# A change to a kernel

A Trainium2 kernel in raw Bass for eight cores. Each change is traced through the code before it is run; then its result is given, and at the end why.

## The inputs

From the reference program:

~~~python
D_MODEL = 1024
BATCH = 8
SEQ = 4096
DEPTH = 1
GLA_HEADS = 4
GLA_DK = 128
GLA_DV = 256
GLA_QK_W = GLA_HEADS * GLA_DK
GLA_V_W = GLA_HEADS * GLA_DV
GATE_RANK = 16
GATE_NORM = 16.0
CHUNK = 64
CONV_W = 1024
CONV_WIDTH = 3
MIX_W = GLA_V_W + CONV_W
SPLITS = [GLA_QK_W, GLA_QK_W, GLA_V_W, GLA_V_W, GATE_RANK, GATE_RANK,
          CONV_W, CONV_W, CONV_W, CONV_W]
IN_W = sum(SPLITS)
EPS = 1e-6
def setup_inputs(seed: int = 0) -> dict:
    key = jax.random.key(seed)
    ks = jax.random.split(key, 14)
    nrm = lambda k_, shp, sc: jax.random.normal(k_, shp, jnp.float32) * sc
    return {
        "x": nrm(ks[0], (BATCH, SEQ, D_MODEL), 1.0),
        "norm_g": 1.0 + nrm(ks[1], (DEPTH, D_MODEL), 0.02),
        "w_in": nrm(ks[2], (DEPTH, D_MODEL, IN_W), D_MODEL ** -0.5),
        "w_gk_f": nrm(ks[3], (DEPTH, GATE_RANK, GLA_QK_W), GATE_RANK ** -0.5),
        "b_gk_f": nrm(ks[4], (DEPTH, GLA_QK_W), 0.1),
        "w_gk_b": nrm(ks[5], (DEPTH, GATE_RANK, GLA_QK_W), GATE_RANK ** -0.5),
        "b_gk_b": nrm(ks[6], (DEPTH, GLA_QK_W), 0.1),
        "gla_norm_g": 1.0 + nrm(ks[7], (DEPTH, GLA_DV), 0.02),
        "conv_w": nrm(ks[8], (DEPTH, CONV_WIDTH, CONV_W), CONV_WIDTH ** -0.5),
        "conv_b": nrm(ks[9], (DEPTH, CONV_W), 0.02),
        "w_out": nrm(ks[10], (DEPTH, MIX_W, D_MODEL), MIX_W ** -0.5),
        "final_g": 1.0 + nrm(ks[11], (D_MODEL,), 0.02),
    }
~~~

## The kernel

This version passes the check below. Parts that the changes do not touch are left out, as marked.

~~~python
import numpy as np
from contextlib import ExitStack
import concourse.bass as bass
import concourse.mybir as mybir
from concourse.bass_utils import run_bass_kernel_spmd
F32 = mybir.dt.float32
BF16 = mybir.dt.bfloat16
I16 = mybir.dt.int16
AF = mybir.ActivationFunctionType
ALU = mybir.AluOpType
D = 1024
KC = 8
NH = 4
IN_W = 7200
EPS = 1e-6
OQ, OK_, OV, OZA, OLR, OB, OC, OH, OZC = 0, 512, 1024, 2048, 3072, 3104, 4128, 5152, 6176
QSCALE = 128.0 ** -0.5
CONV_OFF = (OH, OC, OZC, OB)
NCOL = 50
CONV_BANK = (2, 3, 0, 1)
SCALE_AT = (18, 19, 21, 22, 24, 25, 27, 28)
def build(S=4096):
    NT = S // 128
    NG = S // 512
    UNITS = KC * NG
    U_END = (2 * NG, 4 * NG, 6 * NG, 8 * NG)
    nc = bass.Bass("TRN2", target_bir_lowering=False, dynamic_dma_scratch_size=8192)
    x_d = nc.dram_tensor("x", [S, D], F32, kind="ExternalInput").ap()
    cols_d = nc.dram_tensor("cols", [128, NCOL], F32, kind="ExternalInput").ap()
    w_cv_d = nc.dram_tensor("w_cv", [KC, 128, 4, KC * 128], F32, kind="ExternalInput").ap()
    w_hd_d = nc.dram_tensor("w_hd", [NH, 128, KC, 768], F32, kind="ExternalInput").ap()
    w_lr_d = nc.dram_tensor("w_lr", [128, KC * 32], F32, kind="ExternalInput").ap()
    w_gk_f_d = nc.dram_tensor("w_gk_f", [16, 512], F32, kind="ExternalInput").ap()
    w_gk_b_d = nc.dram_tensor("w_gk_b", [16, 512], F32, kind="ExternalInput").ap()
    w_out_d = nc.dram_tensor("w_out", [2048, D], F32, kind="ExternalInput").ap()
    final_g_d = nc.dram_tensor("final_g", [D], F32, kind="ExternalInput").ap()
    out_d = nc.dram_tensor("out", [S, D], F32, kind="ExternalOutput").ap()
    yT_d = nc.dram_tensor("yT_scratch", [16, 128, S], BF16, kind="Internal").ap()
    wos_d = nc.dram_tensor("wos_scratch", [128, 8, D], BF16, kind="Internal").ap()
    t2_d = nc.dram_tensor("t2_scratch", [NH, NG, 128, 1024], F32, kind="Internal").ap()
    w_out_v = w_out_d.rearrange("(c p) d -> p c d", p=128)
    yT_v = yT_d.rearrange("c p s -> p c s")
    def unit_at(i):
        if i < 2 * NG:
            return i % 2, i // 2
        return i // NG, i % NG
    def unit_of(c, g):
        return 2 * g + c if c < 2 else c * NG + g
    def unit_before(i):
        return i - (2 if i < 2 * NG else 1)
    def summed_with(i):
        g = unit_at(i)[1]
        return ([unit_before(i)] if g else []) + ([i] if g == NG - 1 else [])
    sum_order = [j for i in range(UNITS) for j in summed_with(i)]
    sum_no = {j: k for k, j in enumerate(sum_order)}
# ... lines 56 to 67 left out
    def number(bank, key):
        fills[bank] += 1
        fill_no[key] = (bank, fills[bank])
    def first_part(h, n):
        lo, hi = 4 * U_END[h], 4 * U_END[h + 1]
        if n < 0:
            return lo
        return min(hi, lo + 2 + n * (hi - lo - 2) // (NT - 1))
# ... lines 76 to 117 left out
    with ExitStack() as st:
        def sb(name, shape, dt, stack=st, side=None):
            return stack.enter_context(nc.sbuf_tensor(name, shape, dt, side=side))
        def sem(name):
            return st.enter_context(nc.semaphore(name))
        ps = st.enter_context(nc.psum_tensor("ps", [128, 8, 512], F32))
        psh = ps.bitcast(BF16)
        ident = sb("ident", [128, 128], BF16, side="right")
# ... lines 126 to 128 left out
        gcol, gngc, bgk = cols[:, 0:8], cols[:, 8:10], cols[:, 10:18]
        cw, cb = cols[:, 18:42], cols[:, 42:50]
# ... lines 131 to 137 left out
        junk_o = sb("junk_o", [128, 256], BF16, side="right")
        T = [sb("T%d" % i, [128, 256], F32, side="right") for i in range(2)]
        with ExitStack() as p1:
            gexp = sb("gexp", [128, KC, 128], F32, p1, "right")
            junk_x = sb("junk_x", [128, D], BF16, p1, "right")
            xt = [sb("xt%d" % i, [128, D], F32, p1, "right") for i in range(6)]
            xn = [sb("xn%d" % i, [128, D], BF16, p1, "right") for i in range(4)]
# ... lines 145 to 164 left out
        t2r = [sb("t2r%d" % i, [128, 4, 256], F32) for i in range(2)]
# ... lines 166 to 168 left out
        with ExitStack() as pr:
            sp = sb("sp", [128, 2, 512], F32, pr)
            cum = sb("cum", [128, 2, 512], F32, pr)
            E = sb("E", [128, 2, 512], F32, pr)
# ... lines 173 to 179 left out
            yc = [sb("yc%d" % i, [128, 512], BF16, pf) for i in range(2)]
            sf = [sb("sf%d" % i, [128, 256], BF16, pf) for i in range(4)]
            ytok = [sb("ytok%d" % i, [128, 256], BF16, pf) for i in range(4)]
        with ExitStack() as py:
            y3 = sb("y3", [128, 2, S], BF16, py)
        wob = r4[1].bitcast(BF16)
        def wo_at(c):
            return (4, 0, 12, 8)[c // 4] + c % 4
        full_s = [sem("bank%d_filled" % b) for b in range(8)]
        free_s = [sem("bank%d_evacuated" % b) for b in range(8)]
        s_cst, s_ld, s_wg, s_wlr = sem("const_set"), sem("const_loaded"), sem("wg_loaded"), sem("wlr_loaded")
        s_nb, s_gexp = sem("nbias_done"), sem("gexp_done")
        s_x = [sem("x_loaded%d" % i) for i in range(6)]
        s_ss, s_ln, s_rstd = sem("sumsq_done"), sem("ln_done"), sem("rstd_done")
        s_xa, s_xd = sem("xn_left_done"), sem("xn_right_done")
        s_wc = [[sem("wc%d_%d_loaded" % (i, j)) for j in range(4)] for i in range(2)]
        s_whd = sem("whd_loaded")
        s_sgz, s_halo = sem("sgz_steps"), sem("halo_done")
        s_ta, s_tb, s_tc, s_yc = sem("tap1_done"), sem("tap0_done"), sem("tap2_done"), sem("yc_done")
# ... lines 199 to 212 left out
        s_out = [sem("out_stored%d" % i) for i in range(3)]
        def full(key):
            bank, no = fill_no[key]
            return full_s[bank], no
        def free(key):
            bank, no = fill_no[key]
            return free_s[bank], no
        def stat_cols(i):
            o = 4 * (i % 16)
            return stat[:, o:o + 1], stat[:, o + 1:o + 2], stat[:, o + 2:o + 3]
        def tile_cols(t):
            o = 4 * (t % 4)
            return stat_t[:, o:o + 1], stat_t[:, o + 1:o + 2], stat_t[:, o + 2:o + 3]
        def odd_states(h, n):
            return h * (NT // 2 - 1) + (NT - 1 - n) // 2 + 1
        def group_of(r):
            return NG - 1 - r % NG
        with nc.Block() as block:
            @block.tensor
            def _(e):
                def before(key):
                    bank, no = fill_no[key]
                    if no > 1:
                        e.wait_ge(free_s[bank], no - 1)
                    return bank
                def conv_part(p):
                    i, part = divmod(p, 4)
                    c, g = unit_at(i)
                    b = before(("conv", p))
                    if g == 0:
                        e.wait_ge(s_wc[c % 2][part], 16 * (c // 2 + 1))
                    if c == 0 and part == 0:
                        e.wait_ge(*free(("x", 4 * g + 2)))
                        e.wait_ge(*free(("x", 4 * g + 3)))
                    for k in range(KC):
                        ins = e.matmul(ps[:, b, :], lhsT=wc[c % 2][:, part, k, :], rhs=hT[:, g, k, :],
                                       start=(k == 0), stop=(k == KC - 1))
                    ins.then_inc(full_s[b], 1)
                def lowrank(g):
                    b = before(("lr", g))
                    if g == 0:
                        e.wait_ge(s_wlr, 16)
                    e.wait_ge(*free(("x", 4 * g + 2)))
                    e.wait_ge(*free(("x", 4 * g + 3)))
                    for k in range(KC):
                        ins = e.matmul(ps[0:32, b, :], lhsT=wlr[:, k, :], rhs=hT[:, g, k, :], start=(k == 0), stop=(k == KC - 1))
                    ins.then_inc(full_s[b], 1)
                e.wait_ge(s_cst, 2)
                for t in range(NT):
                    if t >= 4:
                        if t % 4 == 0:
                            lowrank(t // 4 - 1)
                        conv_part(2 * (t - 4))
                    b = before(("x", t))
                    e.wait_ge(s_xd, t + 1)
                    if t >= 4:
                        e.wait_ge(s_xa, t - 3)
                    for c in range(KC):
                        ins = e.transpose(psh[:, b, c * 128:(c + 1) * 128], xn[t % 4][:, c * 128:(c + 1) * 128], ident[:])
                    ins.then_inc(full_s[b], 1)
                    if t >= 4:
                        conv_part(2 * (t - 4) + 1)
                lowrank(NG - 1)
                for p in range(2 * (NT - 4), 2 * NT):
                    conv_part(p)
# ... lines 278 to 288 left out
                    def q_proj(r):
                        b = before(("q", r))
                        if r % NG == 0:
                            e.wait_ge(s_whd, 16 * KC * (h + 1))
                        for k in range(KC):
                            ins = e.matmul(ps[:, b, :], lhsT=whd[:, k, 0:128], rhs=hT[:, group_of(r), k, :], start=(k == 0), stop=(k == KC - 1))
                        ins.then_inc(full_s[b], 1)
                    def k_proj(r):
                        b = before(("k", r))
                        for k in range(KC):
                            ins = e.matmul(ps[:, b, :], lhsT=whd[:, k, 128:256], rhs=hT[:, group_of(r), k, :], start=(k == 0), stop=(k == KC - 1))
                        ins.then_inc(full_s[b], 1)
# ... lines 301 to 383 left out
                    def fwd_product(n):
                        b = before(("S", h * NT + n))
                        if n == 0:
                            e.wait_ge(*free(("vz_lo", h * NG + NG - 1)))
                        e.matmul(ps[:, b, 0:256], lhsT=ktokf[:, n, :], rhs=v[:, n, :], start=True, stop=True).then_inc(full_s[b], 1)
# ... lines 389 to 435 left out
                EARLY = list(range(8, 16)) + list(range(6))
                LATE = [6, 7]
                def out_late(t, half):
                    e.wait_ge(*free(("Y", 16 * (NH - 1) + t // 2)))
                    out_mm(t, half, LATE)
# ... lines 441 to 461 left out
            def _(e):
                def rms_rstd(i, src, n_elems, junk_ap):
                    ss, lnv, rstd = stat_cols(i)
                    e.activation(out=junk_ap, in_=src, func=AF.Square, accum_out=ss).then_inc(s_ss, 1)
                    e.wait_ge(s_ss, i + 1)
                    e.activation(out=lnv, in_=ss, func=AF.Ln, bias=EPS, scale=1.0 / n_elems).then_inc(s_ln, 1)
                    e.wait_ge(s_ln, i + 1)
                    e.activation(out=rstd, in_=lnv, func=AF.Exp, scale=-0.5).then_inc(s_rstd, 1)
                def conv_part(p):
                    i, part = divmod(p, 4)
                    if part == 0:
                        e.wait_ge(*full(("conv", p)))
                        if i >= 2:
                            e.wait_ge(*free(("conv", 4 * (i - 2) + 1)))
                        e.activation(out=hcs[i % 2][:], in_=ps[:, CONV_BANK[0], :], func=AF.Copy).then_inc(free_s[CONV_BANK[0]], 1)
                    elif part == 2:
                        s = sgz[i % 3]
                        e.wait_ge(*full(("conv", p)))
                        if i >= 3:
                            e.wait_ge(s_yc, sum_no[i - 3] + 1)
                        e.activation(out=s[:], in_=ps[:, CONV_BANK[2], :], func=AF.Exp, scale=-1.0).then_inc(s_sgz, 1)
                        e.wait_ge(s_sgz, 3 * i + 1)
                        e.activation(out=s[:], in_=s[:], func=AF.Ln, bias=1.0, scale=1.0).then_inc(s_sgz, 1)
                        e.wait_ge(s_sgz, 3 * i + 2)
                        e.activation(out=s[:], in_=s[:], func=AF.Exp, scale=-1.0).then_inc(s_sgz, 1)
                def lr_evac(g):
                    e.wait_ge(*full(("lr", g)))
                    e.activation(out=lrT[:, g * 512:(g + 1) * 512], in_=ps[0:32, 6, :], func=AF.Copy).then_inc(free_s[6], 1)
                for t in range(NT):
                    e.wait_ge(s_x[t % 6], 16 * (t // 6 + 1))
                    rms_rstd(t, xt[t % 6][:], D, junk_x[:])
                    if t >= 4:
                        e.wait_ge(*full(("x", t - 4)))
                        e.wait_ge(s_rstd, t + 1)
                        e.activation(out=xn[t % 4][:, 0:512], in_=xt[t % 6][:, 0:512], func=AF.Copy, scale=stat_cols(t)[2]).then_inc(s_xa, 1)
                    if t >= 6:
                        if t % 4 == 2:
                            lr_evac(t // 4 - 1)
                        conv_part(2 * (t - 6))
                        conv_part(2 * (t - 6) + 1)
                for p in range(2 * (NT - 6), 2 * (NT - 4)):
                    conv_part(p)
                lr_evac(NG - 1)
                for p in range(2 * (NT - 4), 2 * NT):
                    conv_part(p)
                e.wait_ge(s_nb, 1)
                def gate_sp(r):
                    h = r // NG
                    e.wait_ge(*full(("gkf", r)))
                    if r % NG == 0:
                        e.wait_ge(*free(("conv", 4 * (U_END[h] - 1) + 1)))
                    if r:
                        e.wait_ge(s_cum, 2 * r)
                    e.activation(out=sp[:, 0, :], in_=ps[:, 0, :], func=AF.Exp, bias=nbias[:, h:h + 1], scale=-1.0).then_inc(free_s[0], 1)
                    e.wait_ge(*full(("gkb", r)))
                    e.activation(out=sp[:, 1, :], in_=ps[:, 1, :], func=AF.Exp, bias=nbias[:, 4 + h:5 + h], scale=-1.0).then_inc(free_s[1], 1)
                    e.wait_ge(*free(("gkf", r)))
                    e.wait_ge(*free(("gkb", r)))
                    e.activation(out=sp[:], in_=sp[:], func=AF.Ln, bias=1.0, scale=1.0).then_inc(s_sp, 1)
                def decays(r):
                    h = r // NG
# ... lines 523 to 544 left out
                def score_copy(which, r):
                    n = 4 * group_of(r) + (2 if which == "A1" else 0)
                    e.wait_ge(*full((which, r)))
                    e.activation(out=attm[:, n:n + 2, :], in_=ps[:, 1, 0:256].rearrange("p (j t) -> p j t", j=2), func=AF.Copy).then_inc(s_att, 1)
                def out_rstd(i):
                    e.wait_ge(*full(("O", i)))
                    rms_rstd(NT + i, ps[:, 4 + i % 2, 0:256], 256, junk_o[:])
# ... lines 552 to 586 left out
                def tile_rstd(t):
                    for half in range(2):
                        e.wait_ge(*free(("out", 2 * t + half)))
                    ss, lnv, rstd = tile_cols(t)
                    e.activation(out=junk_r[:], in_=r4[t % 3][:], func=AF.Square, accum_out=ss).then_inc(s_tss, 1)
                    e.wait_ge(s_tss, t + 1)
                    e.activation(out=lnv, in_=ss, func=AF.Ln, bias=EPS, scale=1.0 / D).then_inc(s_tln, 1)
                    e.wait_ge(s_tln, t + 1)
                    e.activation(out=rstd, in_=lnv, func=AF.Exp, scale=-0.5).then_inc(s_trstd, 1)
                hb = (NH - 1) * NT
                for n in range(5):
# ... lines 598 to 609 left out
            def _(e):
                def conv_part(p):
                    i, part = divmod(p, 4)
                    b = CONV_BANK[part]
                    s = sgz[i % 3]
                    if part:
                        e.wait_ge(*full(("conv", p)))
                    if part == 1:
                        e.wait_ge(*free(("conv", p - 1)))
                        if i >= 3:
                            e.wait_ge(s_tc, sum_no[i - 3] + 1)
                        e.tensor_tensor(out=u[i % 3][:, 1:513], in0=ps[:, b, :], in1=hcs[i % 2][:], op=ALU.mult).then_inc(free_s[b], 1)
                    elif part == 2:
                        e.wait_ge(s_sgz, 3 * i + 3)
                        e.tensor_tensor(out=s[:], in0=ps[:, b, :], in1=s[:], op=ALU.mult).then_inc(free_s[b], 1)
                    elif part == 3:
                        e.wait_ge(*free(("conv", p - 1)))
                        e.tensor_tensor(out=s[:], in0=ps[:, b, :], in1=s[:], op=ALU.mult).then_inc(free_s[b], 1)
                        for j in summed_with(i):
                            conv_taps(j)
                def conv_taps(i):
                    c, no = unit_at(i)[0], sum_no[i]
                    w, t = u[i % 3], t1[no % 2]
                    e.wait_ge(s_ta, no + 1)
                    e.wait_ge(s_halo, halo_no[i])
                    e.scalar_tensor_tensor(out=t[:], in0=w[:, 0:512], scalar=cw[:, c:c + 1], in1=t[:],
                                           op0=ALU.mult, op1=ALU.add).then_inc(s_tb, 1)
                    e.wait_ge(s_tb, no + 1)
                    e.scalar_tensor_tensor(out=t[:], in0=w[:, 2:514], scalar=cw[:, 16 + c:17 + c], in1=t[:],
                                           op0=ALU.mult, op1=ALU.add).then_inc(s_tc, 1)
                e.wait_ge(s_ld, 16)
                e.tensor_scalar(out=nbias[:], in0=bgk, scalar1=-1.0, scalar2=None, op0=ALU.mult).then_inc(s_nb, 1)
                e.wait_ge(s_cst, 3)
                for c in range(KC):
                    e.tensor_scalar(out=gexp[:, c, :], in0=gexp[:, c, :], scalar1=gcol[:, c:c + 1], scalar2=None,
                                    op0=ALU.mult).then_inc(s_gexp, 1)
                e.wait_ge(s_gexp, KC)
                def x_evac(t):
                    e.wait_ge(*full(("x", t)))
                    e.tensor_tensor(out=hT[:, t // 4, :, (t % 4) * 128:(t % 4 + 1) * 128],
                                    in0=psh[:, 4 + t % 2, :].rearrange("p (c t) -> p c t", c=KC),
                                    in1=gexp[:], op=ALU.mult).then_inc(free_s[4 + t % 2], 1)
                for t in range(NT + 2):
                    if t < NT:
                        if t >= 4:
                            e.wait_ge(*full(("x", t - 4)))
                        e.wait_ge(s_rstd, t + 1)
                        left = 512 if t >= 4 else 0
                        e.tensor_scalar(out=xn[t % 4][:, left:D], in0=xt[t % 6][:, left:D], scalar1=stat_cols(t)[2], scalar2=None,
                                        op0=ALU.mult).then_inc(s_xd, 1)
                    if t >= 2:
                        x_evac(t - 2)
                    if t >= 6:
                        conv_part(2 * (t - 6))
                        conv_part(2 * (t - 6) + 1)
                for p in range(2 * (NT - 4), 2 * NT):
                    conv_part(p)
                def scans(r):
                    e.wait_ge(s_sp, r + 1)
                    if r % NG == 0:
                        e.wait_ge(s_tc, U_END[r // NG])
                    if r:
                        e.wait_ge(s_Ei, r)
                    e.tensor_tensor_scan(out=cum[:, 0, :], data0=rm[:], data1=sp[:, 0, :], initial=0.0,
                                         op0=ALU.mult, op1=ALU.add).then_inc(s_cum, 1)
                    e.tensor_tensor_scan(out=cum[:, 1, ::-1], data0=rm[:], data1=sp[:, 1, ::-1], initial=0.0,
                                         op0=ALU.mult, op1=ALU.add).then_inc(s_cum, 1)
                def q_decays(r):
                    tok = slice(group_of(r) * 512, (group_of(r) + 1) * 512)
                    e.wait_ge(*full(("q", r)))
                    e.wait_ge(s_E, r + 1)
                    e.scalar_tensor_tensor(out=qf[:, tok], in0=ps[:, 2, :], scalar=QSCALE, in1=E[:, 0, :], op0=ALU.mult, op1=ALU.mult)
                    e.scalar_tensor_tensor(out=qb[:, tok], in0=ps[:, 2, :], scalar=QSCALE, in1=E[:, 1, :],
                                           op0=ALU.mult, op1=ALU.mult).then_inc(free_s[2], 1)
                def k_decays(r):
                    e.wait_ge(*full(("k", r)))
                    e.wait_ge(s_Ei, r + 1)
                    e.tensor_tensor(out=kf[:], in0=ps[:, 3, :], in1=Ei[:, 0, :], op=ALU.mult)
                    e.tensor_tensor(out=kb[:], in0=ps[:, 3, :], in1=Ei[:, 1, :], op=ALU.mult).then_inc(free_s[3], 1)
                def key_copies(r):
                    g = group_of(r)
                    e.wait_ge(*full(("T", r)))
                    e.tensor_copy(out=ktokb[:], in_=psh[:, 0, 0:512].rearrange("p (j d) -> p j d", j=4))
                    e.tensor_copy(out=ktokf[:, 4 * g:4 * g + 4, :],
                                  in_=psh[:, 0, 512:1024].rearrange("p (j d) -> p j d", j=4)).then_inc(free_s[0], 1)
                def score_merge(which, r):
                    n = 4 * group_of(r) + (2 if which == "A1" else 0)
                    e.wait_ge(s_att, 2 * r + (2 if which == "A1" else 1))
                    e.copy_predicated(out=attm[:, n:n + 2, :], mask=pmask[:].bitcast(I16),
                                      data=ps[:, 1, 256:512].rearrange("p (j t) -> p j t", j=2)).then_inc(free_s[1], 1)
                def z_gate(which, r):
                    g = group_of(r)
                    b, j = (4, 2) if which == "vz_hi" else (6, 0)
                    i = 2 * r + (0 if which == "vz_hi" else 1)
                    e.wait_ge(s_sg, 3 * i + 3)
                    if which == "vz_hi" and g < NG - 2:
                        e.wait_ge(s_t2st[g % 2], 16 * (3 * (r // NG) + (NG - 1 - g) // 2))
                    e.tensor_tensor(out=t2r[g % 2][:, j:j + 2, :], in0=ps[:, b:b + 2, 256:512], in1=sg[i % 2][:], op=ALU.mult).then_inc(free_s[b], 1)
                def bwd_states(which, r):
                    h, g = r // NG, group_of(r)
                    n0 = 4 * g + (3 if which == "S_hi" else 1)
                    e.wait_ge(*full((which, r)))
                    e.wait_ge(s_D, 2 * (r + 1))
                    for j in range(2):
# ... lines 714 to 728 left out
                        else:
                            e.wait_ge(*free(("S_hi", r) if which == "S_lo" else ("S_lo", r - 1)))
                        e.scalar_tensor_tensor(out=T[n % 2][:], in0=T[(n + 1) % 2][:], scalar=Dall[:, 1, n + 1:n + 2],
                                               in1=src, op0=ALU.mult, op1=ALU.add).then_inc(last, 1)
                def y_evac(m):
                    h, m1 = divmod(m, 16)
                    g = m1 // 2
                    i = h * NG + g
                    e.wait_ge(*full(("Y", m)))
                    src = psh[:, 6, 0:512].rearrange("p (j t) -> p j t", j=2)
                    if h == NH - 1:
                        e.tensor_copy(out=y3[:, :, m1 * 256:(m1 + 1) * 256], in_=src).then_inc(free_s[6], 1)
                    else:
                        if m1 % 2 == 0 and i >= 2:
                            e.wait_ge(s_yst[i % 2], 16 * (i // 2))
                        e.tensor_copy(out=ystg[i % 2][:, :, (m1 % 2) * 256:(m1 % 2 + 1) * 256], in_=src).then_inc(free_s[6], 1)
                def fwd_state(h, n):
                    i = h * NT + n
                    e.wait_ge(*full(("S", i)))
                    if n == 0:
                        e.wait_ge(s_sbs, (NT - 1) * (h + 1))
                        e.tensor_copy(out=T[0][:], in_=ps[:, 7, 0:256]).then_inc(free_s[7], 1)
                        return
                    if n >= 2:
                        e.wait_ge(s_sf, h * (NT - 1) + n - 1)
                    e.wait_ge(*free(("S", i - 1)))
                    e.scalar_tensor_tensor(out=T[n % 2][:], in0=T[(n + 1) % 2][:], scalar=Dall[:, 0, n - 1:n],
                                           in1=ps[:, 7, 0:256], op0=ALU.mult, op1=ALU.add).then_inc(free_s[7], 1)
                def y_gate(i):
                    h, n = divmod(i, NT)
                    g = n // 4
                    e.wait_ge(s_rstd, NT + i + 1)
                    if n % 4 == 0 and g >= 2:
                        e.wait_ge(s_t2ld[g % 2], 16 * (3 * h + g // 2))
                    if i >= 4:
                        e.wait_ge(*full(("Y", (i - 4) // 2)))
                    e.scalar_tensor_tensor(out=ytok[i % 4][:], in0=ps[:, 4 + i % 2, 0:256], scalar=stat_cols(NT + i)[2],
                                           in1=t2r[g % 2][:, n % 4, :], op0=ALU.mult, op1=ALU.mult).then_inc(free_s[4 + i % 2], 1)
                e.wait_ge(s_cst, 9)
                for h in range(NH):
                    r0 = h * NG
                    if h:
# ... lines 771 to 808 left out
                def slot(n):
                    if n < NT - 1:
                        fwd_state(NH - 1, n)
                    if n:
                        y_gate((NH - 1) * NT + n - 1)
                    if n % 2 == 0 and n >= 4:
                        y_evac(16 * (NH - 1) + (n - 4) // 2)
# ... lines 816 to 824 left out
                def final(t):
                    e.wait_ge(s_trstd, t + 1)
                    if t == 0:
                        e.wait_ge(s_fg, 16)
                    r = r4[t % 3]
                    e.scalar_tensor_tensor(out=r[:], in0=r[:], scalar=tile_cols(t)[2], in1=fg[:],
                                           op0=ALU.mult, op1=ALU.mult).then_inc(s_fin, 1)
# ... lines 832 to 856 left out
            def _(e):
                e.memset(ident[:], 0.0).then_inc(s_cst, 1)
                e.wait_ge(s_cst, 1)
                e.affine_select(out=ident[:], in_=ident[:], compare_op=ALU.not_equal, fill=1.0, base=0,
                                pattern=[[-1, 128]], channel_multiplier=1).then_inc(s_cst, 1)
                e.dma_start(out=wlr[:].rearrange("p k r -> p (k r)"), in_=w_lr_d).then_inc(s_wlr, 16)
                e.memset(gexp[:], 1.0).then_inc(s_cst, 1)
                def load_wc(c, part):
                    if c >= 2:
                        e.wait_ge(*full(("conv", 4 * unit_of(c - 2, NG - 1) + part)))
                    e.dma_start(out=wc[c % 2][:, part, :, :].rearrange("p k c -> p (k c)"), in_=w_cv_d[c, :, part, :]
                                ).then_inc(s_wc[c % 2][part], 16)
                def load_whd(h, k):
                    if h and k == 0:
                        e.wait_ge(*full(("vz_lo", h * NG - 1)))
                    e.dma_start(out=whd[:, k, :], in_=w_hd_d[h, :, k, :]).then_inc(s_whd, 16)
                e.wait_ge(s_x[2], 16)
                for part in range(4):
                    load_wc(0, part)
                e.memset(wg[:], 0.0).then_inc(s_cst, 1)
                e.memset(rm[:], 1.0).then_inc(s_cst, 1)
                e.memset(pmask[:], 1.0).then_inc(s_cst, 1)
                e.wait_ge(s_x[5], 16)
                for part in range(4):
                    load_wc(1, part)
                e.wait_ge(s_cst, 6)
                e.memset(rm[:, 0:512:128], 0.0).then_inc(s_cst, 1)
                for j in range(2):
                    e.affine_select(out=pmask[:, j, :], in_=pmask[:, j, :], compare_op=ALU.is_gt, fill=0.0, base=0,
                                    pattern=[[-1, 128]], channel_multiplier=1).then_inc(s_cst, 1)
                e.dma_start(out=wg[0:16, 0, :], in_=w_gk_f_d).then_inc(s_wg, 16)
                e.dma_start(out=wg[16:32, 1, :], in_=w_gk_b_d).then_inc(s_wg, 16)
                def conv_part(p):
                    i, part = divmod(p, 4)
                    c, g = unit_at(i)
                    if part == 1:
                        e.wait_ge(*free(("conv", p)))
                        w = u[i % 3]
                        if g:
                            prev = u[unit_before(i) % 3]
                            e.tensor_copy(out=w[:, 0:1], in_=prev[:, 512:513]).then_inc(s_halo, 1)
                            e.tensor_copy(out=prev[:, 513:514], in_=w[:, 1:2]).then_inc(s_halo, 1)
                        else:
                            e.memset(w[:, 0:1], 0.0).then_inc(s_halo, 1)
                        if g == NG - 1:
                            e.memset(w[:, 513:514], 0.0).then_inc(s_halo, 1)
                        for j in summed_with(i):
                            no = sum_no[j]
                            if no >= 2:
                                e.wait_ge(s_yc, no - 1)
                            e.tensor_scalar(out=t1[no % 2][:], in0=u[j % 3][:, 1:513], scalar1=cw[:, 8 + c:9 + c],
                                            scalar2=cb[:, c:c + 1], op0=ALU.mult, op1=ALU.add).then_inc(s_ta, 1)
                    elif part == 3:
                        for j in summed_with(i):
                            conv_end(j)
                def conv_end(i):
                    no = sum_no[i]
                    e.wait_ge(s_tc, no + 1)
                    if no >= 2:
                        e.wait_ge(s_ycst[no % 2], 16 * (no // 2))
                    e.tensor_tensor(out=yc[no % 2][:], in0=t1[no % 2][:], in1=sgz[i % 3][:], op=ALU.mult).then_inc(s_yc, 1)
                e.wait_ge(s_ld, 16)
                for p in range(4 * U_END[0]):
                    if p >= 16 and p % 4 == 0 and p < 16 + 4 * KC:
# ... lines 921 to 924 left out
                def decay_ends(r):
                    g = group_of(r)
                    e.wait_ge(s_E, r + 1)
                    e.tensor_copy(out=Dall[:, 0, 4 * g:4 * g + 4], in_=E[:, 0, 127:512:128]).then_inc(s_D, 1)
                    e.tensor_copy(out=Dall[:, 1, 4 * g:4 * g + 4], in_=E[:, 1, 0:512:128]).then_inc(s_D, 1)
                def bwd_casts(which, r):
# ... lines 931 to 933 left out
                    for n in (n0, n0 - 1):
# ... lines 935 to 940 left out
                        e.tensor_scalar(out=sbs[:, n - 1, :], in0=T[n % 2][:], scalar1=Dall[:, 1, n:n + 1], scalar2=None,
                                        op0=ALU.mult).then_inc(s_sbs, 1)
                def fwd_cast(h, n):
                    i = h * NT + n
                    e.wait_ge(*free(("S", i)))
                    if n >= 3:
                        e.wait_ge(*full(("O", i - 3)))
                    e.tensor_scalar(out=sf[(n + 1) % 4][:], in0=T[n % 2][:], scalar1=Dall[:, 0, n:n + 1], scalar2=None,
                                    op0=ALU.mult).then_inc(s_sf, 1)
                def load_wo(j):
                    e.wait_ge(*full(("vz_lo", (NH - 1) * NG + j)))
                    c = 8 + 4 * j
                    e.dma_start(out=wo[:, wo_at(c):wo_at(c) + 4, :], in_=w_out_v[:, c:c + 4, :]).then_inc(s_wol[2 + j], 16)
# ... lines 954 to 981 left out
                def store_out(t):
                    e.wait_ge(s_fin, t + 1)
                    e.dma_start(out=out_d[t * 128:(t + 1) * 128, :], in_=r4[t % 3][:]).then_inc(s_out[t % 3], 16)
# ... lines 985 to 999 left out
            def _(e):
                def load_x(t):
                    if t >= 6:
                        e.wait_ge(s_xd, t - 5)
                    if t >= 10:
                        e.wait_ge(s_xa, t - 9)
                    e.dma_start(out=xt[t % 6][:], in_=x_d[t * 128:(t + 1) * 128, :]).then_inc(s_x[t % 6], 16)
                for t in range(2):
                    load_x(t)
                e.dma_start(out=cols[:], in_=cols_d).then_inc(s_ld, 16)
                def store_yc(i):
                    c, g = unit_at(i)
                    no = sum_no[i]
                    e.wait_ge(s_yc, no + 1)
                    e.dma_start(out=yT_v[:, 8 + c, g * 512:(g + 1) * 512], in_=yc[no % 2][:]).then_inc(s_ycst[no % 2], 16)
                def store_after(p):
                    i, part = divmod(p, 4)
                    if part == 3:
                        for j in summed_with(i):
                            store_yc(j)
                for t in range(2, NT):
                    load_x(t)
                    if t >= 10:
                        store_after(2 * (t - 10))
                        store_after(2 * (t - 10) + 1)
                for p in range(2 * (NT - 10), 2 * NT):
                    store_after(p)
                def store_t2(r):
                    h, g = r // NG, group_of(r)
                    e.wait_ge(*free(("vz_hi", r)))
                    e.wait_ge(*free(("vz_lo", r)))
                    e.dma_start(out=t2_d[h, g], in_=t2r[g % 2][:].rearrange("p t v -> p (t v)")).then_inc(s_t2st[g % 2], 16)
                def load_t2(h, g):
                    for j2 in range(2):
                        e.wait_ge(*free(("O", h * NT + 4 * (g - 2) + 2 + j2)))
                    e.wait_ge(s_t2st[g % 2], 48 * (h + 1))
                    e.dma_start(out=t2r[g % 2][:].rearrange("p t v -> p (t v)"), in_=t2_d[h, g]).then_inc(s_t2ld[g % 2], 16)
                def store_y(m):
                    h, g = m // 16, m % 16 // 2
                    i = h * NG + g
                    e.wait_ge(*free(("Y", m)))
                    e.dma_start(out=yT_v[:, 2 * h:2 * h + 2, g * 512:(g + 1) * 512], in_=ystg[i % 2][:]).then_inc(s_yst[i % 2], 16)
                def stage_w_out(c):
                    if c == 0:
                        for part in range(4):
                            e.wait_ge(*full(("conv", 4 * unit_of(KC - 2, NG - 1) + part)))
                    else:
                        e.wait_ge(s_wos, c)
                    e.dma_start(out=r4[0][:], in_=w_out_v[:, c, :]).then_inc(s_wst, 16)
                def keep_w_out(c):
                    e.wait_ge(s_wos, c + 1)
                    e.dma_start(out=wos_d[:, c, :], in_=wob[:, (c % 2) * D:(c % 2 + 1) * D]).then_inc(s_wost[c % 2], 16)
                def load_wo(j):
                    e.wait_ge(*full(("vz_lo", (NH - 1) * NG + 2 + j)))
                    for i in range(2):
                        e.wait_ge(s_wost[i], 64)
                    e.dma_start(out=wo[:, wo_at(4 * j):wo_at(4 * j) + 4, :], in_=wos_d[:, 4 * j:4 * j + 4, :]).then_inc(s_wol[j], 16)
# ... lines 1057 to 1068 left out
                def load_x4(t):
                    if t >= 3:
                        for half in range(2):
                            e.wait_ge(*free(("out", 2 * (t - 3) + half)))
                    e.dma_start(out=x4[t % 3][:], in_=x_d[t * 128:(t + 1) * 128, :]).then_inc(s_x4[t % 3], 16)
# ... lines 1074 to 1118 left out
_NC_CACHE = {}
def kernel(x, norm_g, w_in, w_gk_f, b_gk_f, w_gk_b, b_gk_b, gla_norm_g, conv_w, conv_b, w_out, final_g):
    x = np.asarray(x, dtype=np.float32)
    B, S, _ = x.shape
    if S not in _NC_CACHE:
# ... lines 1124 to 1147 left out
~~~

## The check

Each version is built for the chip and then run in the instruction-level simulator with its race detector on. The run must end, and the outputs must be finite and agree with the reference within bounds. A version can fail by a data race, a semaphore race, a deadlock, NaN or inf, wrong values, a read of memory that it has not written, or a refusal by the build. The simulator fills memory that was never written with NaN and refuses most reads of bytes that still belong to an earlier tile.

## Change 1, to the kernel above

~~~diff
--- before.py
+++ after.py
@@ -40,14 +40,29 @@
     t2_d = nc.dram_tensor("t2_scratch", [NH, NG, 128, 1024], F32, kind="Internal").ap()
     w_out_v = w_out_d.rearrange("(c p) d -> p c d", p=128)
     yT_v = yT_d.rearrange("c p s -> p c s")
+    FIRST = [(0, 0), (0, 1), (1, 0), (1, 1)] + [(c, g) for g in range(2, NG) for c in range(2)]
     def unit_at(i):
-        if i < 2 * NG:
-            return i % 2, i // 2
-        return i // NG, i % NG
+        return FIRST[i] if i < 2 * NG else (i // NG, i % NG)
     def unit_of(c, g):
-        return 2 * g + c if c < 2 else c * NG + g
+        return FIRST.index((c, g)) if c < 2 else c * NG + g
     def unit_before(i):
-        return i - (2 if i < 2 * NG else 1)
+        c, g = unit_at(i)
+        return unit_of(c, g - 1)
+    def ring(i):
+        return i % 4 if i < 2 * NG else i % 3
+    def ring_before(i):
+        for j in range(i - 1, -1, -1):
+            if ring(j) == ring(i):
+                return j
+        return None
+    def parts_at(t):
+        if t < 4:
+            return []
+        if t < 8:
+            return [t - 4]
+        if t < 12:
+            return list(range(4 + 3 * (t - 8), 7 + 3 * (t - 8)))
+        return [16 + 2 * (t - 12), 17 + 2 * (t - 12)]
     def summed_with(i):
         g = unit_at(i)[1]
         return ([unit_before(i)] if g else []) + ([i] if g == NG - 1 else [])
@@ -138,7 +153,6 @@
         junk_o = sb("junk_o", [128, 256], BF16, side="right")
         T = [sb("T%d" % i, [128, 256], F32, side="right") for i in range(2)]
         with ExitStack() as p1:
-            gexp = sb("gexp", [128, KC, 128], F32, p1, "right")
             junk_x = sb("junk_x", [128, D], BF16, p1, "right")
             xt = [sb("xt%d" % i, [128, D], F32, p1, "right") for i in range(6)]
             xn = [sb("xn%d" % i, [128, D], BF16, p1, "right") for i in range(4)]
@@ -180,6 +194,8 @@
             yc = [sb("yc%d" % i, [128, 512], BF16, pf) for i in range(2)]
             sf = [sb("sf%d" % i, [128, 256], BF16, pf) for i in range(4)]
             ytok = [sb("ytok%d" % i, [128, 256], BF16, pf) for i in range(4)]
+        u.append(t2r[0][:].rearrange("p t v -> p (t v)")[:, 0:514])
+        sgz.append(t2r[1][:].rearrange("p t v -> p (t v)")[:, 0:512])
         with ExitStack() as py:
             y3 = sb("y3", [128, 2, S], BF16, py)
         wob = r4[1].bitcast(BF16)
@@ -188,7 +204,7 @@
         full_s = [sem("bank%d_filled" % b) for b in range(8)]
         free_s = [sem("bank%d_evacuated" % b) for b in range(8)]
         s_cst, s_ld, s_wg, s_wlr = sem("const_set"), sem("const_loaded"), sem("wg_loaded"), sem("wlr_loaded")
-        s_nb, s_gexp = sem("nbias_done"), sem("gexp_done")
+        s_nb = sem("nbias_done")
         s_x = [sem("x_loaded%d" % i) for i in range(6)]
         s_ss, s_ln, s_rstd = sem("sumsq_done"), sem("ln_done"), sem("rstd_done")
         s_xa, s_xd = sem("xn_left_done"), sem("xn_right_done")
@@ -262,16 +278,18 @@
                     if t >= 4:
                         if t % 4 == 0:
                             lowrank(t // 4 - 1)
-                        conv_part(2 * (t - 4))
+                    parts = parts_at(t)
+                    for p in parts[:(len(parts) + 1) // 2]:
+                        conv_part(p)
                     b = before(("x", t))
                     e.wait_ge(s_xd, t + 1)
-                    if t >= 4:
-                        e.wait_ge(s_xa, t - 3)
+                    if t >= 3:
+                        e.wait_ge(s_xa, t - 2)
                     for c in range(KC):
                         ins = e.transpose(psh[:, b, c * 128:(c + 1) * 128], xn[t % 4][:, c * 128:(c + 1) * 128], ident[:])
                     ins.then_inc(full_s[b], 1)
-                    if t >= 4:
-                        conv_part(2 * (t - 4) + 1)
+                    for p in parts[(len(parts) + 1) // 2:]:
+                        conv_part(p)
                 lowrank(NG - 1)
                 for p in range(2 * (NT - 4), 2 * NT):
                     conv_part(p)
@@ -475,10 +493,10 @@
                             e.wait_ge(*free(("conv", 4 * (i - 2) + 1)))
                         e.activation(out=hcs[i % 2][:], in_=ps[:, CONV_BANK[0], :], func=AF.Copy).then_inc(free_s[CONV_BANK[0]], 1)
                     elif part == 2:
-                        s = sgz[i % 3]
+                        s = sgz[ring(i)]
                         e.wait_ge(*full(("conv", p)))
-                        if i >= 3:
-                            e.wait_ge(s_yc, sum_no[i - 3] + 1)
+                        if ring_before(i) is not None:
+                            e.wait_ge(s_yc, sum_no[ring_before(i)] + 1)
                         e.activation(out=s[:], in_=ps[:, CONV_BANK[2], :], func=AF.Exp, scale=-1.0).then_inc(s_sgz, 1)
                         e.wait_ge(s_sgz, 3 * i + 1)
                         e.activation(out=s[:], in_=s[:], func=AF.Ln, bias=1.0, scale=1.0).then_inc(s_sgz, 1)
@@ -487,19 +505,22 @@
                 def lr_evac(g):
                     e.wait_ge(*full(("lr", g)))
                     e.activation(out=lrT[:, g * 512:(g + 1) * 512], in_=ps[0:32, 6, :], func=AF.Copy).then_inc(free_s[6], 1)
+                e.wait_ge(s_cst, 2)
+                e.activation(out=junk_o[:, 0:128], in_=ident[:], func=AF.Square)
                 for t in range(NT):
                     e.wait_ge(s_x[t % 6], 16 * (t // 6 + 1))
                     rms_rstd(t, xt[t % 6][:], D, junk_x[:])
-                    if t >= 4:
-                        e.wait_ge(*full(("x", t - 4)))
+                    if t >= 3:
+                        if t >= 4:
+                            e.wait_ge(*full(("x", t - 4)))
                         e.wait_ge(s_rstd, t + 1)
                         e.activation(out=xn[t % 4][:, 0:512], in_=xt[t % 6][:, 0:512], func=AF.Copy, scale=stat_cols(t)[2]).then_inc(s_xa, 1)
                     if t >= 6:
                         if t % 4 == 2:
                             lr_evac(t // 4 - 1)
-                        conv_part(2 * (t - 6))
-                        conv_part(2 * (t - 6) + 1)
-                for p in range(2 * (NT - 6), 2 * (NT - 4)):
+                        for p in parts_at(t - 2):
+                            conv_part(p)
+                for p in parts_at(NT - 2) + parts_at(NT - 1):
                     conv_part(p)
                 lr_evac(NG - 1)
                 for p in range(2 * (NT - 4), 2 * NT):
@@ -611,14 +632,14 @@
                 def conv_part(p):
                     i, part = divmod(p, 4)
                     b = CONV_BANK[part]
-                    s = sgz[i % 3]
+                    s = sgz[ring(i)]
                     if part:
                         e.wait_ge(*full(("conv", p)))
                     if part == 1:
                         e.wait_ge(*free(("conv", p - 1)))
-                        if i >= 3:
-                            e.wait_ge(s_tc, sum_no[i - 3] + 1)
-                        e.tensor_tensor(out=u[i % 3][:, 1:513], in0=ps[:, b, :], in1=hcs[i % 2][:], op=ALU.mult).then_inc(free_s[b], 1)
+                        if ring_before(i) is not None:
+                            e.wait_ge(s_tc, sum_no[ring_before(i)] + 1)
+                        e.tensor_tensor(out=u[ring(i)][:, 1:513], in0=ps[:, b, :], in1=hcs[i % 2][:], op=ALU.mult).then_inc(free_s[b], 1)
                     elif part == 2:
                         e.wait_ge(s_sgz, 3 * i + 3)
                         e.tensor_tensor(out=s[:], in0=ps[:, b, :], in1=s[:], op=ALU.mult).then_inc(free_s[b], 1)
@@ -629,7 +650,7 @@
                             conv_taps(j)
                 def conv_taps(i):
                     c, no = unit_at(i)[0], sum_no[i]
-                    w, t = u[i % 3], t1[no % 2]
+                    w, t = u[ring(i)], t1[no % 2]
                     e.wait_ge(s_ta, no + 1)
                     e.wait_ge(s_halo, halo_no[i])
                     e.scalar_tensor_tensor(out=t[:], in0=w[:, 0:512], scalar=cw[:, c:c + 1], in1=t[:],
@@ -639,29 +660,30 @@
                                            op0=ALU.mult, op1=ALU.add).then_inc(s_tc, 1)
                 e.wait_ge(s_ld, 16)
                 e.tensor_scalar(out=nbias[:], in0=bgk, scalar1=-1.0, scalar2=None, op0=ALU.mult).then_inc(s_nb, 1)
-                e.wait_ge(s_cst, 3)
-                for c in range(KC):
-                    e.tensor_scalar(out=gexp[:, c, :], in0=gexp[:, c, :], scalar1=gcol[:, c:c + 1], scalar2=None,
-                                    op0=ALU.mult).then_inc(s_gexp, 1)
-                e.wait_ge(s_gexp, KC)
                 def x_evac(t):
                     e.wait_ge(*full(("x", t)))
                     e.tensor_tensor(out=hT[:, t // 4, :, (t % 4) * 128:(t % 4 + 1) * 128],
                                     in0=psh[:, 4 + t % 2, :].rearrange("p (c t) -> p c t", c=KC),
-                                    in1=gexp[:], op=ALU.mult).then_inc(free_s[4 + t % 2], 1)
-                for t in range(NT + 2):
+                                    in1=gcol.unsqueeze(2).to_broadcast([128, KC, 128]), op=ALU.mult).then_inc(free_s[4 + t % 2], 1)
+                def x_scale(t):
+                    if t >= 4:
+                        e.wait_ge(*full(("x", t - 4)))
+                    e.wait_ge(s_rstd, t + 1)
+                    left = 512 if t >= 3 else 0
+                    e.tensor_scalar(out=xn[t % 4][:, left:D], in0=xt[t % 6][:, left:D], scalar1=stat_cols(t)[2], scalar2=None,
+                                    op0=ALU.mult).then_inc(s_xd, 1)
+                for t in (0, 2):
+                    x_scale(t)
+                    x_scale(t + 1)
+                    x_evac(t)
+                    x_evac(t + 1)
+                for t in range(4, NT + 2):
                     if t < NT:
-                        if t >= 4:
-                            e.wait_ge(*full(("x", t - 4)))
-                        e.wait_ge(s_rstd, t + 1)
-                        left = 512 if t >= 4 else 0
-                        e.tensor_scalar(out=xn[t % 4][:, left:D], in0=xt[t % 6][:, left:D], scalar1=stat_cols(t)[2], scalar2=None,
-                                        op0=ALU.mult).then_inc(s_xd, 1)
-                    if t >= 2:
+                        x_scale(t)
+                    if t >= 6:
                         x_evac(t - 2)
-                    if t >= 6:
-                        conv_part(2 * (t - 6))
-                        conv_part(2 * (t - 6) + 1)
+                        for p in parts_at(t - 2):
+                            conv_part(p)
                 for p in range(2 * (NT - 4), 2 * NT):
                     conv_part(p)
                 def scans(r):
@@ -702,6 +724,8 @@
                     b, j = (4, 2) if which == "vz_hi" else (6, 0)
                     i = 2 * r + (0 if which == "vz_hi" else 1)
                     e.wait_ge(s_sg, 3 * i + 3)
+                    if r == 0:
+                        e.wait_ge(s_yc, U_END[0])
                     if which == "vz_hi" and g < NG - 2:
                         e.wait_ge(s_t2st[g % 2], 16 * (3 * (r // NG) + (NG - 1 - g) // 2))
                     e.tensor_tensor(out=t2r[g % 2][:, j:j + 2, :], in0=ps[:, b:b + 2, 256:512], in1=sg[i % 2][:], op=ALU.mult).then_inc(free_s[b], 1)
@@ -764,7 +788,7 @@
                         e.wait_ge(*full(("Y", (i - 4) // 2)))
                     e.scalar_tensor_tensor(out=ytok[i % 4][:], in0=ps[:, 4 + i % 2, 0:256], scalar=stat_cols(NT + i)[2],
                                            in1=t2r[g % 2][:, n % 4, :], op0=ALU.mult, op1=ALU.mult).then_inc(free_s[4 + i % 2], 1)
-                e.wait_ge(s_cst, 9)
+                e.wait_ge(s_cst, 8)
                 for h in range(NH):
                     r0 = h * NG
                     if h:
@@ -860,7 +884,6 @@
                 e.affine_select(out=ident[:], in_=ident[:], compare_op=ALU.not_equal, fill=1.0, base=0,
                                 pattern=[[-1, 128]], channel_multiplier=1).then_inc(s_cst, 1)
                 e.dma_start(out=wlr[:].rearrange("p k r -> p (k r)"), in_=w_lr_d).then_inc(s_wlr, 16)
-                e.memset(gexp[:], 1.0).then_inc(s_cst, 1)
                 def load_wc(c, part):
                     if c >= 2:
                         e.wait_ge(*full(("conv", 4 * unit_of(c - 2, NG - 1) + part)))
@@ -876,24 +899,24 @@
                 e.memset(wg[:], 0.0).then_inc(s_cst, 1)
                 e.memset(rm[:], 1.0).then_inc(s_cst, 1)
                 e.memset(pmask[:], 1.0).then_inc(s_cst, 1)
-                e.wait_ge(s_x[5], 16)
-                for part in range(4):
-                    load_wc(1, part)
-                e.wait_ge(s_cst, 6)
+                e.wait_ge(s_cst, 5)
                 e.memset(rm[:, 0:512:128], 0.0).then_inc(s_cst, 1)
                 for j in range(2):
                     e.affine_select(out=pmask[:, j, :], in_=pmask[:, j, :], compare_op=ALU.is_gt, fill=0.0, base=0,
                                     pattern=[[-1, 128]], channel_multiplier=1).then_inc(s_cst, 1)
                 e.dma_start(out=wg[0:16, 0, :], in_=w_gk_f_d).then_inc(s_wg, 16)
                 e.dma_start(out=wg[16:32, 1, :], in_=w_gk_b_d).then_inc(s_wg, 16)
+                e.wait_ge(s_x[0], 32)
+                for part in range(4):
+                    load_wc(1, part)
                 def conv_part(p):
                     i, part = divmod(p, 4)
                     c, g = unit_at(i)
                     if part == 1:
                         e.wait_ge(*free(("conv", p)))
-                        w = u[i % 3]
+                        w = u[ring(i)]
                         if g:
-                            prev = u[unit_before(i) % 3]
+                            prev = u[ring(unit_before(i))]
                             e.tensor_copy(out=w[:, 0:1], in_=prev[:, 512:513]).then_inc(s_halo, 1)
                             e.tensor_copy(out=prev[:, 513:514], in_=w[:, 1:2]).then_inc(s_halo, 1)
                         else:
@@ -904,7 +927,7 @@
                             no = sum_no[j]
                             if no >= 2:
                                 e.wait_ge(s_yc, no - 1)
-                            e.tensor_scalar(out=t1[no % 2][:], in0=u[j % 3][:, 1:513], scalar1=cw[:, 8 + c:9 + c],
+                            e.tensor_scalar(out=t1[no % 2][:], in0=u[ring(j)][:, 1:513], scalar1=cw[:, 8 + c:9 + c],
                                             scalar2=cb[:, c:c + 1], op0=ALU.mult, op1=ALU.add).then_inc(s_ta, 1)
                     elif part == 3:
                         for j in summed_with(i):
@@ -914,7 +937,7 @@
                     e.wait_ge(s_tc, no + 1)
                     if no >= 2:
                         e.wait_ge(s_ycst[no % 2], 16 * (no // 2))
-                    e.tensor_tensor(out=yc[no % 2][:], in0=t1[no % 2][:], in1=sgz[i % 3][:], op=ALU.mult).then_inc(s_yc, 1)
+                    e.tensor_tensor(out=yc[no % 2][:], in0=t1[no % 2][:], in1=sgz[ring(i)][:], op=ALU.mult).then_inc(s_yc, 1)
                 e.wait_ge(s_ld, 16)
                 for p in range(4 * U_END[0]):
                     if p >= 16 and p % 4 == 0 and p < 16 + 4 * KC:
@@ -1001,11 +1024,14 @@
                 def load_x(t):
                     if t >= 6:
                         e.wait_ge(s_xd, t - 5)
-                    if t >= 10:
-                        e.wait_ge(s_xa, t - 9)
+                    if t >= 9:
+                        e.wait_ge(s_xa, t - 8)
+                    if 4 <= t < 7:
+                        e.wait_ge(s_wc[0][t - 3], 16)
+                    elif t in (8, 9):
+                        e.wait_ge(s_wc[1][2 * (t - 8) + 1], 16)
                     e.dma_start(out=xt[t % 6][:], in_=x_d[t * 128:(t + 1) * 128, :]).then_inc(s_x[t % 6], 16)
-                for t in range(2):
-                    load_x(t)
+                load_x(0)
                 e.dma_start(out=cols[:], in_=cols_d).then_inc(s_ld, 16)
                 def store_yc(i):
                     c, g = unit_at(i)
@@ -1017,12 +1043,15 @@
                     if part == 3:
                         for j in summed_with(i):
                             store_yc(j)
-                for t in range(2, NT):
+                for t in range(1, NT):
                     load_x(t)
                     if t >= 10:
-                        store_after(2 * (t - 10))
-                        store_after(2 * (t - 10) + 1)
-                for p in range(2 * (NT - 10), 2 * NT):
+                        for p in parts_at(t - 6):
+                            store_after(p)
+                for t in range(NT - 6, NT):
+                    for p in parts_at(t):
+                        store_after(p)
+                for p in range(2 * (NT - 4), 2 * NT):
                     store_after(p)
                 def store_t2(r):
                     h, g = r // NG, group_of(r)
~~~

### Trace

1. The hunks in order.
 - `FIRST`, `unit_at`, `unit_of`, `unit_before`: a new order for the first 16 units. `ring`/`ring_before` choose `u`/`sgz` slots; `parts_at` schedules parts.
 - `gexp` is removed. `u[3]` becomes a view of `t2r[0]`, `sgz[3]` a view of `t2r[1]`; `s_gexp` is gone.
 - TensorE: `parts_at`, and `s_xa >= t-2` from t=3.
 - ScalarE: ring indices, a warm-up Square into `junk_o`, left half from tile 3, new part order.
 - VectorE: ring indices, broadcast `gcol`, `x_scale` and a new prologue, `z_gate` wait on `s_yc`, `s_cst` 8.
 - GpSimd: no `gexp` memset, `s_cst` 5, `wc[1]` loads moved behind `s_x[0] >= 32`, ring indices.
 - SP: `load_x` waits, `store_after` order.

2. Does every part run once on every engine? NT=32, NG=8. `parts_at`: t=4..7 gives 0..3, t=8..11 gives 4..15, t=12 gives 16,17, t=31 gives 54,55; then 56..63. TensorE covers t=4..31 plus the tail. ScalarE: `parts_at(4..29)`, then 30 and 31, then the tail. VectorE: t-2 = 4..31, then the tail. SP: t-6 = 4..25, then 26..31, then the tail. All give 0..63 in ascending order.

3. Unit order: 0=(0,0), 1=(0,1), 2=(1,0), 3=(1,1), 4=(0,2), 5=(1,2), ... 14=(0,7), 15=(1,7). Sums: unit 1 sums 0, 3 sums 2, 4 sums 1, 5 sums 3, 14 sums 12 and 14, 15 sums 13 and 15. So `sum_order` starts 0,2,1,3,4 and counts 16 by unit 15. `halo_no` is built in left-out lines, whose count cannot be checked.

4. Is a ring slot reused too early? Unit 4 (slot 0) waits `s_tc >= 1`: sum 0 is finished at part 7, and `s_halo` was met before it, so unit 1's halo read of `u[0]` is done. Unit 5 (slot 1) waits for `sum_no[1]+1` = 3, reached at part 19, before part 21. Unit 7 (slot 3) waits 4, reached at part 23. Unit 4's halo partner is `u[ring(1)]` = `u[1]`, still live. The border: unit 16 has slot 1, previous user 13, wait 15; unit 17 slot 2, user 14, wait 14; unit 18 slot 0, user 12; unit 19 slot 1, user 16. All are summed by unit 15 or later in order. `sgz` waits on `s_yc` by the same numbers.

5. Could the `sgz` wait deadlock? ScalarE's part 22 needs `s_yc >= 3`, from `conv_end(1)` in GpSimd's part 19, which needs unit 4's parts, VectorE's taps and SP's store of sum 0 (`s_ycst[0] >= 16`). No part later than 19 is involved.

6. Dense stretch t=8..11, where TensorE is ahead of the evacuations. t=8: `lowrank(1)` needs x6, x7 freed; x7 is evacuated in VectorE's t=9, which needs x9 loaded, `full x5`, ScalarE's t=9: none needs TensorE's t=8. t=9: part 8 (bank 2) needs part 4 evacuated in ScalarE's t=10, which needs x10 and `full x6`, then `lr_evac(1)`: available. t=10: part 11 (bank 1) needs part 7, VectorE t=11, which evacuates x9 (filled at TensorE t=9) and not x10. t=11: part 14 (bank 0) needs part 10, VectorE t=12, evacuating x10, filled. t=12: `lowrank(2)` needs x11 freed at VectorE t=13; part 17 needs part 13, same trip. No circle.

7. Loads. GpSimd: `s_x[2] >= 16`, `wc[0]`, memsets, then `s_x[0] >= 32` (x0 and x6), then `wc[1]`. SP: x4, x5, x6 wait on `wc[0]` parts 1, 2, 3, which need only x2. x6 needs `s_xd >= 1`. x8 and x9 wait on `wc[1]` parts 1 and 3, after x6; x7 waits on no weight. No cycle. Can the 32 be met by other increments? x6 is issued after x0 was consumed, x12 only after `s_xd >= 7`, past x6. Unambiguous.

8. `s_xa`: ScalarE now counts from tile 3, so tile k is count k-2. TensorE waits t-2; `load_x(t)` overwrites tile t-6, count t-8, from t=9. Both match. `x_scale(3)` leaves the left 512 to ScalarE; tile 0..2 are whole.

9. VectorE prologue: scale 0,1, evacuate 0,1, scale 2,3, evacuate 2,3; TensorE needs `s_xd` 1..4 and `s_xa >= 1` for tile 3, given by ScalarE's t=3, which needs only x3. The main loop evacuates 4..31.

10. SP stores: at t=15 part 7 waits `s_yc >= 1`, which needs VectorE's t=11; x up to 15 is already issued. The lag of four tiles repeats later.

11. `s_cst`: ident 1, 2; wg 3, rm 4, pmask 5; then 6, 7, 8. Waits at 2, 5, 8 fit. The removed wait of 3 guarded `gexp` only; `gcol` is guarded by VectorE's own `s_ld >= 16`. An SBUF operand beside one PSUM operand is legal, since the Trainium skill allows one PSUM tensor input per VectorE instruction.

12. The warm-up Square reads `ident` after `s_cst >= 2` and writes `junk_o` without an increment. Its next writer is ScalarE's own `rms_rstd(NT+i)`, after many ScalarE completions waited on; that queue is strict FIFO by the Trainium skill.

13. Do the `t2r` views collide? Within the first phase: `t2r` is allocated on the left before `pr`/`pf`, whose conv buffers (`yc` and its neighbours) already run beside `p1`'s right-side tiles; a tile below them on the same stack does not reach `p1`. The allocations between are left out. Sizes: 514 and 512 of 1024 F32. Columns 0 and 513 of `u[3]` are written by halos (units 3 and 5 first) before any tap.

14. Against `z_gate`: the first writer is r=0 (g=7, `t2r[1]`), then r=1 (`t2r[0]`), on one VectorE queue behind `e.wait_ge(s_yc, U_END[0])` = 16, i.e. all 16 `conv_end`s. Those follow every tap and halo of slot 3. GpSimd reaches them in its first loop, before head work. Units from 16 on use `i % 3`, never slot 3.

15. `load_wc(2)` waits on `unit_of(0, 7)` = 14 as before; unit 2's weight wait (c=1, g=0) sits at part 8. Unseen use of the old slot formula or of `s_cst` cannot be judged.

16. Forecast: no fault found. The riskiest access is the conv use of `t2r` as a fourth slot; `e.wait_ge(s_yc, U_END[0])` closes it. Remaining doubt is the unseen layout and view calls. A pass is expected.

Verdict before the run: it passes the check (chance of passing: 79 in 100).

### Result

The version passed the check.

## Why change 1 passed

A near version failed with a data race:

~~~text
RaceCondition: Single-core race (core 0)
WRITE(ident) without proper synchronization with prior op READ(ident) which is Activation instruction #1, but this WRITE is only synchronized with Activation instructions through #0.
Prior Instruction I-8161 : ACT Activation out=[dt.bfloat16@junk_x_set:[[1024, 128], [1, 128]]] in=[dt.bfloat16@ident_set:[[128, 128], [1, 128]], 0, 1, 0] func=ActivationFunctionType.Square 
[cut]
~~~

From that version to this one:

~~~diff
--- before.py
+++ after.py
@@ -506,6 +506,6 @@
                     e.wait_ge(*full(("lr", g)))
                     e.activation(out=lrT[:, g * 512:(g + 1) * 512], in_=ps[0:32, 6, :], func=AF.Copy).then_inc(free_s[6], 1)
-                e.wait_ge(s_cst, 1)
-                e.activation(out=junk_x[:, 0:128], in_=ident[:], func=AF.Square)
+                e.wait_ge(s_cst, 2)
+                e.activation(out=junk_o[:, 0:128], in_=ident[:], func=AF.Square)
                 for t in range(NT):
                     e.wait_ge(s_x[t % 6], 16 * (t // 6 + 1))
~~~

The easiest place to break was the new warm-up read of `ident` on ScalarE. GpSimd writes `ident` twice: `e.memset(ident[:], 0.0)` raises `s_cst` to 1, and the in-place `affine_select` raises it to 2.

The passing version waits with `e.wait_ge(s_cst, 2)`, so both writes have completed before the Square reads. No printed line writes `ident` later.

The near version waited for 1 only. Its Square could read while `affine_select` was still writing. The message names a READ of `ident` by an Activation Square with output `junk_x`, and a WRITE of `ident` ordered only after Activation #0. The writer's line is cut; it is the `affine_select`, the only printed write after the count of 1, since raising the wait to 2 orders the Square after that write and no other, and with it the version passed.

The rule comes from the code and the message: a reader on another engine must be ordered after the last write, not just the first (here by waiting for the last write's count), unless the later write is ordered after the reader. The same hunk moves the output from `junk_x`, which `rms_rstd(0, ...)` rewrites next, to `junk_o`. The printed message does not complain of that.

The other large risk is the `t2r` views serving as fourth `u` and `sgz` slots. At `r == 0`, `e.wait_ge(s_yc, U_END[0])` holds `z_gate` until the first 16 sums, which include those of the units that use the fourth slots, have ended.

The trace in hindsight. The forecast was right.

Steps 11 and 12 decide the place where the near version broke: `ident` reaches counts 1 and 2, and the Square reads after 2. Step 12 does not say that a wait for 1 would race with `affine_select`, and step 16 names the `t2r` slots as riskiest instead.

Recounted and agreeing: `unit_of(0, 7)` is 14; `sum_no[13]` is 14, so unit 16 waits for 15; part 11 needs part 7, which VectorE takes at t=11.

Step 13 rests on left-out allocations, step 3 on the left-out `halo_no`, and step 12's next writer of `junk_o` on printed lines only. The pass settles these for the simulator; a chip run is not run.

To carry over. When a warm-up instruction on another engine reads a constant that is built in several writes on one counting semaphore, check that its wait names the count of the last write, and see who next writes its scratch output.
